# A change to a kernel

A Trainium2 kernel in raw Bass for eight cores. Each change is traced through the code before it is run; then its result is given, and at the end why.

## The inputs

From the reference program:

~~~python
D_MODEL = 1024
BATCH = 4
SEQ = 4096
DEPTH = 1
GRID_W = 64
HEAD_DIM = 64
D_ATTN = D_MODEL // 2
N_Q_HEADS = D_ATTN // HEAD_DIM
N_KV_HEADS = 2
Q_PER_KV = N_Q_HEADS // N_KV_HEADS
D_KV = N_KV_HEADS * HEAD_DIM
Q_BLOCK = 128
ROPE_THETA = 10000.0
AXIS_DIM = HEAD_DIM // 2
N_FREQ = AXIS_DIM // 2
D_LRU = D_MODEL // 2
LRU_BLOCKS = 8
LRU_BLOCK_W = D_LRU // LRU_BLOCKS
LRU_C = 8.0
CONV_W = 4
CONV_PAD = (2, 1)
N_DIR = 2
D_MIX = D_ATTN + D_LRU
D_IN = D_ATTN + 2 * D_KV + 2 * D_LRU
D_FF = 4 * D_MODEL
D_PLE = 256
NORM_EPS = 1e-6
def setup_inputs(seed: int = 0) -> dict:
    key = jax.random.key(seed)
    ks = jax.random.split(key, 24)
    f32 = jnp.float32
    nrm = lambda k, shape, s: jax.random.normal(k, shape, f32) * s
    gain = lambda k, shape: 1.0 + 0.02 * jax.random.normal(k, shape, f32)
    u = jax.random.uniform(ks[12], (DEPTH, N_DIR, D_LRU), f32, 0.9, 0.999)
    a0 = u ** (1.0 / LRU_C)
    lam = jnp.log(a0) - jnp.log1p(-a0)
    return {
        "x": nrm(ks[0], (BATCH, SEQ, D_MODEL), 1.0),
        "p": nrm(ks[1], (DEPTH, BATCH, SEQ, D_PLE), 1.0),
        "mix_norm": gain(ks[2], (DEPTH, D_MODEL)),
        "w_in": nrm(ks[3], (DEPTH, D_MODEL, D_IN), D_MODEL ** -0.5),
        "q_norm": gain(ks[4], (DEPTH, HEAD_DIM)),
        "k_norm": gain(ks[5], (DEPTH, HEAD_DIM)),
        "conv_w": nrm(ks[6], (DEPTH, CONV_W, D_LRU), CONV_W ** -0.5),
        "conv_b": nrm(ks[7], (DEPTH, D_LRU), 0.01),
        "lru_wa": nrm(ks[8], (DEPTH, N_DIR, LRU_BLOCKS, LRU_BLOCK_W, LRU_BLOCK_W), LRU_BLOCK_W ** -0.5),
        "lru_ba": nrm(ks[9], (DEPTH, N_DIR, D_LRU), 0.01),
        "lru_wx": nrm(ks[10], (DEPTH, N_DIR, LRU_BLOCKS, LRU_BLOCK_W, LRU_BLOCK_W), LRU_BLOCK_W ** -0.5),
        "lru_bx": nrm(ks[11], (DEPTH, N_DIR, D_LRU), 0.01),
        "lru_lambda": lam,
        "attn_out_norm": gain(ks[13], (DEPTH, D_ATTN)),
        "lru_out_norm": gain(ks[14], (DEPTH, D_LRU)),
        "w_out": nrm(ks[15], (DEPTH, D_MIX, D_MODEL), D_MIX ** -0.5),
        "mlp_norm": gain(ks[16], (DEPTH, D_MODEL)),
        "w_up": nrm(ks[17], (DEPTH, D_MODEL, D_FF), D_MODEL ** -0.5),
        "w_down": nrm(ks[18], (DEPTH, D_FF, D_MODEL), D_FF ** -0.5),
        "ple_norm": gain(ks[19], (DEPTH, D_MODEL)),
        "w_ple_gate": nrm(ks[20], (DEPTH, D_MODEL, D_MODEL), D_MODEL ** -0.5),
        "w_ple_proj": nrm(ks[21], (DEPTH, D_PLE, D_MODEL), D_PLE ** -0.5),
        "final_norm": gain(ks[22], (D_MODEL,)),
    }
~~~

## The kernel

This version passes the check below. Parts that the changes do not touch are left out, as marked.

~~~python
import numpy as np
import concourse.bass as bass
import concourse.mybir as mybir
from concourse.bass_utils import run_bass_kernel_spmd
F32 = mybir.dt.float32
BF16 = mybir.dt.bfloat16
ALU = mybir.AluOpType
AF = mybir.ActivationFunctionType
AX = mybir.AxisListType
D = 1024
S_FULL = 4096
TOK = 2048
D_IN = 1792
# ... lines 14 to 18 left out
P_MIX, P_MLP, P_PLE, P_CONV, P_CONVB, P_LBA, P_LBX, P_LAM, P_AG, P_LG, P_FG = 0, 8, 16, 24, 44, 48, 56, 64, 72, 76, 80
M_NB, M_TMP, M_THI, M_TLO, M_HBA, M_HBX, M_HCL = 16, 17, 24, 44, 64, 72, 80
class T:
# ... lines 22 to 28 left out
    def c(self, lo, hi, p0=0, np_=128):
        return self.v(lo, [[1, hi - lo]], p0, np_)
    def full(self):
        return self.c(0, self.ncols)
    def rev(self, off, n):
        return self.v(off + n - 1, [[-1, n]])
class Place:
    def __init__(self, nc, at, end):
        self.nc, self.at, self.end = nc, at, end
    def take(self, name, ncols, dt):
        t = T(self.nc, name, ncols, dt, self.at)
        self.at += (ncols * (4 if dt == F32 else 2) + 63) // 64 * 64
        assert self.at <= self.end, (name, self.at, self.end)
        return t
class Count:
    def __init__(self, sem):
        self.sem, self.n = sem, 0
    def on(self, inst):
        inst.then_inc(self.sem, 1)
# ... lines 48 to 125 stand in the diff
def last_use(w):
    k, i = divmod(w, 20)
    p = PIECES[i]
    return USE[(p[0], k) + p[1:]]
def build_program():
# ... lines 131 to 145 left out
    w_in_v = w_in.rearrange("(c p) n -> p c n", p=128)
    xT_v = xT_d.rearrange("(c p) n -> p c n", p=128)
    out_v = out_d.rearrange("(c p) n -> p c n", p=128)
    END = 229344
    K = Place(nc, 16512, END)
# ... lines 151 to 154 left out
    prm = K.take("prm", 96, F32)
# ... lines 156 to 162 left out
    GX = [K.take(f"GX{i}", TOK, BF16) for i in range(4)]
    PT = [K.take(f"PT{i}", 1024, BF16) for i in range(4)]
    dn = [K.take(f"dn{i}", 512, F32) for i in range(2)]
    y0_at = K.at
    y0 = [K.take(f"y0{i}", 512, F32) for i in range(4)]
    ysq_at = K.at
    ysq = [K.take(f"ysq{i}", 512, BF16) for i in range(4)]
    WP = K.take("WP", 2048, BF16)
    r0 = K.at
# ... lines 172 to 179 stand in the diff
    winf = A.take("winf", 8 * 1024, BF16)
    GCq = [A.take(f"GCq{i}", 256, F32) for i in range(2)]
    GSq = [A.take(f"GSq{i}", 256, F32) for i in range(2)]
    GCk = [A.take(f"GCk{i}", 256, F32) for i in range(2)]
    GSk = [A.take(f"GSk{i}", 256, F32) for i in range(2)]
# ... lines 185 to 200 left out
    wsf = [A4.take(f"wsf{c}", 1024, F32) for c in range(8)]
    C = Place(nc, c0, END)
# ... lines 203 to 215 stand in the diff
    rlt = [T(nc, f"rlt{i}", 512, F32, xcb_at + i * 2048) for i in range(2)]
    AT = T(nc, "AT", 32 * 512, BF16, r0)
# ... lines 218 to 231 left out
    def PS(bank, off, dims, p0=0, np_=128):
        st = psf.ap[0][0]
        return bass.AP(psf.tensor, psf.offset + p0 * st + bank * 512 + off, [[st, np_]] + [list(d) for d in dims])
    def PSB(bank, off, dims, p0=0, np_=128):
# ... lines 236 to 251 stand in the diff
    s_qk, s_exp, s_pv, s_ud, s_ua, s_y0, s_ysq = (sem("s_qk"), sem("s_exp"), sem("s_pv"), sem("s_ud"), sem("s_ua"),
                                                  sem("s_y0"), sem("s_ysq"))
    s_fp, s_fa, s_fd = sem("s_fp"), sem("s_fa"), sem("s_fd")
    s_dg, s_gelu, s_xcb, s_aa, s_a2, s_sqt, s_scan, s_yl, s_ylq, s_rl, s_yln = (
        sem("s_dg"), sem("s_gelu"), sem("s_xcb"), sem("s_aa"), sem("s_a2"), sem("s_sqt"), sem("s_scan"), sem("s_yl"),
        sem("s_ylq"), sem("s_rl"), sem("s_yln"))
    d_cv = [sem(f"d_cv{i}") for i in range(20)]
    d_ring, d_hx, d_pb, d_out = [sem(f"d_ring{i}") for i in range(N_RING)], sem("d_hx"), sem("d_pb"), sem("d_out")
# ... lines 260 to 263 left out
    def fm_before(blk):
        return 8 * blk if blk <= 4 else 32 + 4 * (blk - 4)
    with nc.Block() as block:
        @block.sync
        def _(e):
            def tabs(blk):
                sl, gl = blk % 2, blk * 512
                if blk >= 2:
                    e.wait_ge(s_tab, blk - 1)
                e.dma_start(out=tabC[sl].v(0, [[64, 4], [1, 64]]),
                            in_=ropeC[gl:gl + 512, :].rearrange("(t p) f -> p t f", p=128)).then_inc(d_tab[sl], 16)
                e.dma_start(out=tabS[sl].v(0, [[64, 4], [1, 64]]),
                            in_=ropeS[gl:gl + 512, :].rearrange("(t p) f -> p t f", p=128)).then_inc(d_tab[sl], 16)
            e.dma_start(out=prm.full(), in_=prm_d[:, :]).then_inc(d_prm, 16)
            e.dma_start(out=gq.full(), in_=gqk.partition_broadcast(128)).then_inc(d_prm, 16)
            for c in range(8):
# ... lines 280 to 286 stand in the diff
                if tb:
                    e.wait_ge(s_fd, EMPTIED[USE["out", tb - 1, 7]][1])
                e.dma_start(out=HX.v(0, [[512, 8], [1, 512]]),
                            in_=xT_v[:, :, tb * 512:(tb + 1) * 512]).then_inc(d_hx, 16)
            def stores(tb):
                for d in range(8):
# ... lines 293 to 299 stand in the diff
                if tb == 0:
                    e.wait_ge(d_cv[i], 16)
                if w >= N_RING:
                    e.wait_ge(s_fp, last_use(w - N_RING) + 1)
# ... lines 304 to 311 left out
        def _(e):
# ... lines 313 to 316 left out
            def square(out, in_):
                return e.tensor_tensor(out=out, in0=in_, in1=in_, op=ALU.mult)
# ... lines 319 to 322 left out
            e.wait_ge(q.sem, q.n)
            q.on(e.affine_select(out=identf.full(), in_=identf.full(), pattern=[[-1, 128]],
                                 compare_op=ALU.not_equal, fill=1.0, base=0, channel_multiplier=1))
            e.wait_ge(q.sem, q.n)
            e.tensor_copy(out=identb.full(), in_=identf.full()).then_inc(s_const, 1)
            for i in range(8):
                i_ = e.memset(VX[i].v(64, [[192, 4], [1, 64]]), 1.0)
# ... lines 330 to 365 stand in the diff
                    i_ = square(ylq[tb % 2].c(cc * 512, (cc + 1) * 512), YLF[cc].c(tb * 512, (tb + 1) * 512))
                i_.then_inc(s_ylq, 1)
            def y_sq(u):
                if u >= 4:
                    e.wait_ge(s_fp, USE["assq", u // 4 - 1] + 1)
                e.wait_ge(s_y0, u + 1)
                square(ysq[u % 4].full(), y0[u % 4].full()).then_inc(s_ysq, 1)
# ... lines 373 to 386 left out
            def down(tb, d, part):
                if part == 3:
                    if d == 0:
                        e.wait_ge(s_fp, USE["hssq", tb, 0] + 1)
                    e.wait_ge(s_h2, 8 * tb + d + 1)
                    h_sq(d)
            def proj(tb, d):
                if d == 0:
                    e.wait_ge(s_fp, USE["hssq", tb, 1] + 1)
# ... lines 396 to 405 stand in the diff
                if u[0] in todo:
                    todo[u[0]](*u[1:])
        @block.tensor
        def _(e):
# ... lines 410 to 416 stand in the diff
                    i_ = mm(PS(6, 0, [[1, 512]]), ones.full(), sqx.c(c * 512, (c + 1) * 512), c == 0, c == 7)
                i_.then_inc(s_ssq, 1)
            def cols(blk):
                e.wait_ge(s_l, blk + 1)
                for i in range(4):
                    i_ = mm(PS(6, i, [[1, 1]]), lb[blk % 2].c(i * 128, (i + 1) * 128, np_=1), onef.c(0, 1, np_=1), True, True)
                i_.then_inc(s_cpe, 1)
# ... lines 424 to 430 left out
                        e.transpose(out=PSB(7, g * 128, [[1, 128]]), in_=qr.c(g * 128, (g + 1) * 128), identity=identb.full())
                e.transpose(out=PSB(7, 512, [[1, 128]]), in_=qr.c(512, 640), identity=identb.full()).then_inc(s_qt, 1)
# ... lines 433 to 438 stand in the diff
                    i_ = mm(PS(4 + n % 2, 0, [[1, 512]]), winf.c(c * 1024 + j * 128, c * 1024 + (j + 1) * 128),
                            xT[blk % 3].c(c * 512, (c + 1) * 512), c == 0, c == 7)
                i_.then_inc(s_fm, 1)
            def qkv(t):
                blk, i = t // 4, t % 4
                x_, b0 = xT[blk % 3], (t % 2) * 2
                if i == 0:
                    e.wait_ge(d_xT[blk % 3], 16 * (blk // 3 + 1))
# ... lines 447 to 449 left out
                for c in range(8):
                    if t == 0:
                        e.wait_ge(s_winq, c + 1)
                    if own(blk):
                        mm(PS(b0, 0, [[1, 512]]), x_.c(c * 512 + i * 128, c * 512 + (i + 1) * 128),
                           winq.c(c * 768, c * 768 + 512), c == 0, c == 7)
                    i_ = mm(PS(b0 + own(blk), 0, [[1, 256]]), x_.c(c * 512 + i * 128, c * 512 + (i + 1) * 128),
                            winq.c(c * 768 + 512, c * 768 + 768), c == 0, c == 7)
# ... lines 458 to 468 stand in the diff
                    fm_group(blk, 2 * i, n + 2 * i)
# ... lines 470 to 477 stand in the diff
            def qk(n):
                qb, g, kt = n // 128, (n // 32) % 4, n % 32
                if n >= 2:
                    e.wait_ge(s_exp, n - 1)
                for h2 in range(2):
                    i_ = mm(PS(2 * (n % 2) + h2, 0, [[1, 512]]),
                            KT[kt // 4].c((kt % 4) * 128, (kt % 4 + 1) * 128, p0=64 * h2, np_=64),
                            QT[qb].c(g * 512, (g + 1) * 512, p0=64 * h2, np_=64), True, True)
                i_.then_inc(s_qk, 1)
            def pv(n):
                u, kt = n // 32, n % 32
                e.wait_ge(s_exp, n + 1)
                if kt == 0 and u >= 1:
                    e.wait_ge(s_ud, 2 * u)
                    e.wait_ge(s_ua, 2 * u)
                for h2 in range(2):
                    vo = (kt % 4) * 192 + 64 * h2
                    i_ = mm(PS(4 + h2, 0, [[1, 512]]), VX[kt // 4].c(vo, vo + 128),
# ... lines 496 to 519 stand in the diff
                e.wait_ge(s_ylq, tb + 1)
                for cc in range(4):
                    i_ = mm(FB(u), ones.full(), ylq[tb % 2].c(cc * 512, (cc + 1) * 512), cc == 0, cc == 3)
                i_.then_inc(s_fp, 1)
            def assq(tb):
# ... lines 525 to 547 left out
            def hssq(tb, k):
# ... lines 549 to 554 left out
            def up(tb, j):
# ... lines 556 to 564 left out
            def down(tb, d, part):
# ... lines 566 to 577 left out
            def pgate(tb, d):
# ... lines 579 to 587 left out
            def proj(tb, d):
# ... lines 589 to 595 left out
                i_.then_inc(s_fp, 1)
            todo = {"conv": conv, "gate": gate, "lssq": lssq, "assq": assq, "out": out, "hssq": hssq, "up": up,
                    "down": down, "pgate": pgate, "proj": proj}
            e.wait_ge(s_qke, 32)
            e.wait_ge(s_fme, 48)
            e.wait_ge(s_vx, 32)
# ... lines 602 to 620 stand in the diff
        def _(e):
            q = Count(q_act)
            def act(out, in_, func, **kw):
                return e.activation(out=out, in_=in_, func=func, **kw)
            loaded = []
            def table(*names):
                if not loaded or loaded[-1] not in names:
                    e.preload_act_table_set(TABLES[names[0]])
                    loaded.append(names[0])
# ... lines 630 to 635 left out
            def squares(blk, half):
                if half == 0:
                    e.wait_ge(d_xT[blk % 3], 16 * (blk // 3 + 1))
                    if blk:
                        e.wait_ge(s_ssq, blk)
                for c in range(4 * half, 4 * half + 4):
                    i_ = act(sqx.c(c * 512, (c + 1) * 512), xT[blk % 3].c(c * 512, (c + 1) * 512), AF.Square)
                if half:
                    i_.then_inc(s_sqx, 1)
            def logs(blk):
                e.wait_ge(s_ssq, blk + 1)
                if blk >= 2:
                    e.wait_ge(s_cpe, blk - 1)
                    e.wait_ge(s_fme, fm_before(blk - 1))
                act(lb[blk % 2].full(), PS(6, 0, [[1, 512]]), AF.Ln, scale=1.0 / D, bias=EPS).then_inc(s_l, 1)
                e.wait_ge(s_l, blk + 1)
                act(sb[blk % 2].full(), lb[blk % 2].full(), AF.Exp, scale=-0.5).then_inc(s_s, 1)
            def columns(blk):
                e.wait_ge(s_cpe, blk + 1)
                act(colS[blk % 2].full(), PS(6, 0, [[1, 4]]), AF.Exp, scale=-0.5)
                act(colE[blk % 2].full(), PS(6, 0, [[1, 4]]), AF.Exp, bias=float(np.log(EPS))).then_inc(s_col, 1)
            def part1(t):
# ... lines 658 to 660 left out
                so, lo = (0, 0) if o else (512, 8)
# ... lines 662 to 667 left out
                act(VX[blk].v(i * 192, [[128, 2], [1, 64]]), PS(b0, vo, [[64, 2], [1, 64]]), AF.Copy,
                    scale=colS[blk % 2].c(i, i + 1)).then_inc(s_vx, 1)
                e.wait_ge(s_ss, t + 1)
                q.on(act(sstb[k].c(10 + lo, 20), sstb[k].c(lo, 10), AF.Ln, scale=1.0 / 64, bias=colE[blk % 2].c(i, i + 1)))
                e.wait_ge(q.sem, q.n)
                act(sstb[k].c(20 + lo, 30), sstb[k].c(10 + lo, 20), AF.Exp, scale=-0.5).then_inc(s_srt, 1)
            def part2(t):
                blk, i = t // 4, t % 4
                e.wait_ge(s_qt, t + 1)
# ... lines 677 to 682 stand in the diff
                e.wait_ge(d_wsq[c], 16)
# ... lines 684 to 704 stand in the diff
                if n >= 4:
                    e.wait_ge(s_pv, n - 3)
                table("tanh", "ln")
                act(PT[n % 4].full(), PS(2 * (n % 2), 0, [[1, 1024]]), AF.Exp, scale=SCALE,
                    bias=misc.c(M_NB, M_NB + 1)).then_inc(s_exp, 1)
            def sums_out(u):
                e.wait_ge(s_pv, 32 * u + 32)
                if u >= 4:
                    e.wait_ge(s_yan, 4 * (u // 4))
                if u >= 2:
# ... lines 715 to 742 stand in the diff
                e.wait_ge(s_fp, USE[u] + 1)
                if tb >= 2:
                    e.wait_ge(s_yln, 4 * (tb - 1))
                act(rlt[tb % 2].full(), FB(u), AF.Ln, scale=1.0 / 512, bias=EPS).then_inc(s_fa, 1)
                e.wait_ge(s_fa, EMPTIED[USE[u]][1])
                act(rlt[tb % 2].full(), rlt[tb % 2].full(), AF.Exp, scale=-0.5).then_inc(s_rl, 1)
            def root(u, ri, scale, power):
                e.wait_ge(s_fp, USE[u] + 1)
# ... lines 751 to 753 left out
            def assq(tb):
# ... lines 755 to 760 left out
            def hssq(tb, k):
# ... lines 762 to 769 left out
            def up(tb, j):
# ... lines 771 to 775 left out
            def h_bf(gcol, d):
                act(hb.c(d * 512, (d + 1) * 512), H.c(d * 512, (d + 1) * 512), AF.Copy,
                    scale=prm.c(gcol + d, gcol + d + 1)).then_inc(s_hb, 1)
            def out_after(tb, d):
                if d == 0 and tb:
                    e.wait_ge(s_fp, USE["pgate", tb - 1, 7] + 1)
                e.wait_ge(s_fd, EMPTIED[USE["out", tb, d]][1])
                h_bf(P_MLP, d)
            def down_after(tb, d, part):
                if part == 3:
                    e.wait_ge(s_h2, 8 * tb + d + 1)
                    h_bf(P_PLE, d)
            def pgate_after(tb, d):
# ... lines 789 to 805 stand in the diff
                        after[before[0]](*before[1:])
                    before = u
        @block.vector
        def _(e):
            q = Count(q_dve)
            def tt(out, in0, in1, op):
                return e.tensor_tensor(out=out, in0=in0, in1=in1, op=op)
            def ts(out, in0, s1, op0):
                return e.tensor_scalar(out=out, in0=in0, scalar1=s1, scalar2=None, op0=op0)
            def stt(out, in0, scalar, in1, op0, op1):
                return e.scalar_tensor_tensor(out=out, in0=in0, scalar=scalar, in1=in1, op0=op0, op1=op1)
            def sync(inst):
                e.wait_ge(q.sem, q.on(inst))
# ... lines 819 to 831 left out
            def tabs(blk):
                sl = blk % 2
# ... lines 834 to 840 left out
            def part1(t):
                blk, i, k = t // 4, t % 4, t % 2
                o, sl = own(blk), blk % 2
# ... lines 844 to 865 left out
                n_ = q.on(tt(t2.v(512, [[64, 2], [32, 2], [1, 32]]), qn.v(576, [[-64, 2], [32, 2], [1, 32]]),
# ... lines 867 to 869 left out
                e.wait_ge(q.sem, n_)
                if o:
                    tt(qr.v(0, [[32, 2], [64, 8], [1, 32]]), sq_.v(0, [[256, 2], [32, 8], [1, 32]]),
                       t2.v(0, [[256, 2], [32, 8], [1, 32]]), ALU.add)
                tt(qr.v(512, [[32, 2], [64, 2], [1, 32]]), sq_.v(512, [[64, 2], [32, 2], [1, 32]]),
                   t2.v(512, [[64, 2], [32, 2], [1, 32]]), ALU.add).then_inc(s_qr, 1)
            def fm_out(blk, j, n):
# ... lines 877 to 891 stand in the diff
            tabs(0)
            for t in range(32):
# ... lines 894 to 896 left out
                part1(t)
                n = fm_before(blk)
                if own(blk):
                    fm_out(blk, 2 * i, n + 2 * i)
# ... lines 901 to 908 stand in the diff
                e.tensor_copy(out=y0[u % 4].c(0, 512, np_=64), in_=PS(4, 0, [[1, 512]], np_=64)).then_inc(s_ud, 1)
            def recip(u, k):
                if k == 0:
                    e.wait_ge(s_ua, 2 * u + 2)
                    e.wait_ge(s_ud, 2 * u + 2)
                q.on(e.reciprocal(out=dn[u % 2].c(k * 128, (k + 1) * 128), in_=dn[u % 2].c(k * 128, (k + 1) * 128)))
# ... lines 915 to 960 stand in the diff
            def assq(tb):
# ... lines 962 to 964 left out
                for g in range(4):
                    stt(yan[g].full(), y0[g].full(), prm.c(P_AG + g, P_AG + g + 1), rr[0].full(), ALU.mult,
                        ALU.mult).then_inc(s_yan, 1)
# ... lines 968 to 979 left out
            def down(tb, d, part):
# ... lines 981 to 992 left out
            def pgate(tb, d):
# ... lines 994 to 1001 left out
            def proj(tb, d):
# ... lines 1003 to 1008 left out
            def hssq(tb, k):
                if k == 2:
                    e.wait_ge(s_r, 4 * tb + 4)
                    e.wait_ge(s_h3, 8 * tb + 8)
                    for d in range(8):
                        stt(ot[d].full(), h(d), prm.c(P_FG + d, P_FG + d + 1), rr[1].full(), ALU.mult, ALU.mult).then_inc(s_o, 1)
            todo = {"conv": conv, "gmul": gmul, "scan": scan, "comb": comb, "lssq": lssq, "assq": assq, "out": out,
# ... lines 1016 to 1032 stand in the diff
                if before and before[0] in after:
                    after[before[0]](*before[1:])
                before = u
    return nc
def _rope_tables_local(t):
# ... lines 1038 to 1040 left out
    col = (pos % 64).astype(np.float32)
# ... lines 1042 to 1046 left out
    C = np.concatenate([cs.reshape(S_FULL, 32), cs.reshape(S_FULL, 32)], axis=1)
# ... lines 1048 to 1058 left out
def prep_inputs(inp):
# ... lines 1060 to 1076 left out
    cols = np.concatenate([qcols, kcols, np.arange(640, D_IN)])
# ... lines 1078 to 1105 left out
    for t in range(2):
# ... lines 1107 to 1112 left out
        prm = np.zeros((128, 96), np.float32)
# ... lines 1114 to 1116 left out
        for cc in range(4):
# ... lines 1118 to 1129 left out
        wbd = np.zeros((16, 128, 128), np.float32)
# ... lines 1131 to 1166 left out
~~~

## The check

Each version is built for the chip and then run in the instruction-level simulator with its race detector on. The run must end, and the outputs must be finite and agree with the reference within bounds. A version can fail by a data race, a semaphore race, a deadlock, NaN or inf, wrong values, a read of memory that it has not written, or a refusal by the build. The simulator fills memory that was never written with NaN and refuses most reads of bytes that still belong to an earlier tile.

## Change 1, to the kernel above

~~~diff
--- before.py
+++ after.py
@@ -48,78 +48,79 @@
         self.n += 1
         return self.n
 NIT = 512
-GATES = [(cc, e, sl) for cc in range(4) for e, sl in ((1, 0), (1, 1), (1, 0), (1, 1), (0, 1), (0, 0))]
-CONVS = [(0, 3, 0), (0, 2, 1)]
-for cc_ in range(4):
-    CONVS += [(cc_, 1, 0), (cc_, 0, 1)] + ([(cc_ + 1, 3, 0), (cc_ + 1, 2, 1)] if cc_ < 3 else [])
+def place_of(cc, p):
+    i = (7 - p) % 4
+    return i if cc % 2 == 0 else 3 - i
+CONVS = [(cc_, 7 - i_, place_of(cc_, 7 - i_)) for cc_ in range(4) for i_ in range(8)]
+GATES = [(cc_, 1, 7 - i_, place_of(cc_, 7 - i_)) if i_ < 8 else (cc_, 0, i_ - 8, place_of(cc_, i_ - 8))
+         for cc_ in range(4) for i_ in range(12)]
+CONV_OF = [g_ // 12 * 8 + (g_ % 12 if g_ % 12 < 8 else 15 - g_ % 12) for g_ in range(48)]
+N_SET = 9
+ROOTS = 6
+def reader_before(n):
+    first = min(g for g in range(48) if CONV_OF[g] == n)
+    return max([g for g in range(first) if GATES[g][3] == CONVS[n][2]] + [-1])
 def lru_units():
-    us = []
-    def conv(n):
-        us.extend(("conv", n, half) for half in range(2))
-    def gate(g):
-        us.extend(("gate", g, ty, half) for ty in range(2) for half in range(2))
-        us.append(("gmul", g))
-    def roots(g):
-        us.append(("sqrt", g))
-        us.extend([("scan", g), ("scan", g + 1)])
-    conv(0)
-    conv(1)
-    us.append(("gelu",))
-    for cc in range(4):
-        g = cc * 6
-        gate(g)
-        gate(g + 1)
-        conv(cc * 4 + 2)
-        conv(cc * 4 + 3)
-        roots(g)
-        gate(g + 2)
-        gate(g + 3)
-        roots(g + 2)
-        gate(g + 4)
-        gate(g + 5)
-        if cc < 3:
-            conv(cc * 4 + 4)
-            conv(cc * 4 + 5)
-        roots(g + 4)
-        us.append(("comb", cc))
+    us = [("conv", n) for n in range(3)]
+    convs, roots = 3, 0
+    for g in range(48):
+        us.append(("gate", g, 0))
+        if convs < 32 and CONV_OF[min(g + 3, 47)] == convs:
+            us.append(("conv", convs))
+            convs += 1
+        us += [("gate", g, 1), ("gmul", g)]
+        if g == 47 or (g % ROOTS == 0 and g):
+            us.append(("sqrt", roots, roots + ROOTS))
+            for k in range(roots, roots + ROOTS):
+                us.append(("scan", k))
+                if k % 12 >= 8:
+                    us.append(("comb", k // 12, k % 12 - 8))
+            roots += ROOTS
     us.extend(("lssq", tb) for tb in range(4))
     return us
 def tail_units(tb):
-    us = [("assq", tb)]
+    us = [("assq", tb), ("gap", 4.3)]
     us += [("out", tb, d) for d in range(8)]
-    us += [("hssq", tb, 0)]
-    us += [("up", tb, j) for j in range(32)]
+    us += [("gap", 1.5)]
+    us += [("up", tb, j) for j in range(4)] + [("hssq", tb, 0)] + [("up", tb, j) for j in range(4, 32)]
     us += [("down", tb, d, part) for d in range(8) for part in range(4)]
-    us += [("hssq", tb, 1), ("pgate", tb, 0)]
+    us += [("gap", 3.0), ("hssq", tb, 1), ("pgate", tb, 0)]
     for d in range(1, 8):
         us += [("pgate", tb, d), ("proj", tb, d - 1)]
-    us += [("proj", tb, 7), ("hssq", tb, 2)]
+    us += [("proj", tb, 7), ("gap", 2.5), ("hssq", tb, 2)]
     return us
-COST = {"conv": 1.5, "gate": 0.97, "gmul": 0.0, "sqrt": 4.8, "scan": 0.0, "comb": 0.5, "gelu": 2.0, "lssq": 2.0,
+COST = {"conv": 0.75, "gate": 0.9, "gmul": 0.0, "sqrt": 6.2, "scan": 0.0, "comb": 0.0, "lssq": 2.0,
         "assq": 0.86, "out": 1.72, "hssq": 1.72, "up": 1.72, "down": 1.72, "pgate": 1.72, "proj": 0.43}
 EMPTIES = {"conv": "d", "gate": "a", "lssq": "a", "assq": "a", "out": "d", "hssq": "a", "up": "a", "down": "d",
            "pgate": "d", "proj": "d"}
-WINDOWS = [(lru_units(), 0, 122)] + [(tail_units(tb), 128 * (tb + 1) + 6, min(128 * (tb + 2) + 6, NIT)) for tb in range(3)]
-SLOTS = [[] for _ in range(NIT)]
+PAIRS = NIT // 2
+THIRD = tail_units(2)
+CUT = THIRD.index(("down", 2, 6, 0))
+WINDOWS = [(lru_units(), 0, 61), (tail_units(0), 67, 131), (tail_units(1), 131, 195), (THIRD[:CUT], 195, 256)]
+SLOTS = [[] for _ in range(PAIRS)]
 for us_, lo_, hi_ in WINDOWS:
-    tot_, sum_ = sum(COST[u_[0]] for u_ in us_), 0.0
-    for u_ in us_:
-        SLOTS[min(hi_ - 1, lo_ + int((hi_ - lo_) * sum_ / tot_))].append(u_)
-        sum_ += COST[u_[0]]
-LAST = tail_units(3)
+    costs_ = [u_[1] if u_[0] == "gap" else COST[u_[0]] for u_ in us_]
+    tot_, sum_ = sum(costs_), 0.0
+    for u_, c_ in zip(us_, costs_):
+        if u_[0] != "gap":
+            SLOTS[min(hi_ - 1, lo_ + int((hi_ - lo_) * sum_ / tot_))].append(u_)
+        sum_ += c_
+LAST = [u_ for u_ in THIRD[CUT:] + tail_units(3) if u_[0] != "gap"]
 UNITS = [u_ for s_ in SLOTS for u_ in s_] + LAST
-USE, EMPTIED = {}, []
-for u_ in UNITS:
+USE, EMPTIED, BANK, USE_BEFORE = {}, [], [], []
+for i_, u_ in enumerate(UNITS):
     if u_[0] in EMPTIES:
         if u_[0] == "down" and u_[3]:
             USE[u_] = USE[u_[:3] + (0,)]
             continue
-        USE[u_] = len(EMPTIED)
+        USE[u_] = k_ = len(EMPTIED)
         e_ = EMPTIES[u_[0]]
         EMPTIED.append((e_, 1 + sum(1 for x_, _ in EMPTIED if x_ == e_)))
-GATE_POS = {u_[1]: i_ for i_, u_ in enumerate(UNITS) if u_[0] == "gmul"}
-CONV_POS = {u_[1]: i_ for i_, u_ in enumerate(UNITS) if u_[0] == "conv"}
-CONV_OF = [max(n_ for n_ in CONV_POS if CONVS[n_][2] == GATES[g_][2] and CONV_POS[n_] < GATE_POS[g_]) for g_ in range(24)]
+        if i_ < len(UNITS) - len(LAST):
+            BANK.append(6 + k_ % 2)
+        else:
+            BANK.append((6, 7, 0, 1, 2, 3)[k_ % 6])
+        USE_BEFORE.append(max([j_ for j_ in range(k_) if BANK[j_] == BANK[k_]] + [-1]))
 PIECES = [("out", 3), ("out", 7)] + [("up", 4 * s_ + 3) for s_ in range(8)] + [("down", d_, 3) for d_ in range(8)] + [
     ("pgate", 3), ("pgate", 7)]
 N_RING = 3
@@ -172,8 +173,9 @@
     A = Place(nc, r0, END)
     XR = [A.take(f"XR{i}", 4100, BF16) for i in range(4)]
     c0 = A.at
+    xT = [None, None, A.take("xT2", 8 * 512, BF16)]
+    A.at += 6144
     sqx = A.take("sqx", 8 * 512, BF16)
-    xT = [None, None, A.take("xT2", 8 * 512, BF16)]
     xT[0] = A.take("xT0", 8 * 512, BF16)
     xT[1] = A.take("xT1", 8 * 512, BF16)
     winq = A.take("winq", 8 * 768, BF16)
@@ -203,13 +205,13 @@
     dg = C.take("dg", 40 * 128, BF16)
     wbd = C.take("wbd", 16 * 128, BF16)
     xc_at = C.at
-    xc = [C.take(f"xc{i}", 1024, F32) for i in range(2)]
+    xc = [C.take(f"xc{i}", 512, F32) for i in range(4)]
     xcb_at = C.at
-    xcb = [C.take(f"xcb{i}", 1024, BF16) for i in range(2)]
-    LR = [C.take(f"lr{i}", 1024, F32) for i in range(4)]
-    LA = [C.take(f"la{i}", 1024, F32) for i in range(4)]
-    LI = [C.take(f"li{i}", 1024, F32) for i in range(4)]
-    HF = [C.take(f"HF{i}", 1024, F32) for i in range(2)]
+    xcb = [C.take(f"xcb{i}", 512, BF16) for i in range(4)]
+    LR = [C.take(f"lr{i}", 512, F32) for i in range(N_SET)]
+    LA = [C.take(f"la{i}", 512, F32) for i in range(N_SET)]
+    LI = [C.take(f"li{i}", 512, F32) for i in range(N_SET)]
+    HF = [C.take(f"HF{i}", 512, F32) for i in range(2)]
     HB = C.take("HB", 2048, F32)
     YLF = [T(nc, f"YLF{i}", TOK, F32, r0 + i * 8256) for i in range(4)]
     ylq = [T(nc, f"ylq{i}", 4 * 512, BF16, xc_at + i * 4096) for i in range(2)]
@@ -236,16 +238,17 @@
         st = psb.ap[0][0]
         return bass.AP(psb.tensor, psb.offset + p0 * st + bank * 1024 + off, [[st, np_]] + [list(d) for d in dims])
     def FB(u):
-        return PS(6 + USE[u] % 2, 0, [[1, 512]])
+        return PS(BANK[USE[u]], 0, [[1, 512]])
     def sem(name):
         return nc.alloc_semaphore(name)
     d_prm, d_wbd, d_wp = sem("d_prm"), sem("d_wbd"), sem("d_wp")
-    d_wsq, d_wsf = [sem(f"d_wsq{c}") for c in range(8)], [sem(f"d_wsf{c}") for c in range(8)]
+    d_wsq, d_wsf, d_wsg = ([sem(f"d_wsq{c}") for c in range(8)], [sem(f"d_wsf{c}") for c in range(8)],
+                           [sem(f"d_wsg{c}") for c in range(8)])
     d_xT, d_tab = [sem(f"d_xT{i}") for i in range(3)], [sem(f"d_tab{i}") for i in range(2)]
     s_const, s_pads, s_lam, s_msc, s_winq, s_winf = (sem("s_const"), sem("s_pads"), sem("s_lam"), sem("s_msc"),
                                                      sem("s_winq"), sem("s_winf"))
     q_act, q_dve, q_pool = sem("q_act"), sem("q_dve"), sem("q_pool")
-    s_sqx, s_ssq, s_l, s_s, s_cpe, s_col = sem("s_sqx"), sem("s_ssq"), sem("s_l"), sem("s_s"), sem("s_cpe"), sem("s_col")
+    s_sqx, s_sqp, s_ssq, s_l, s_s, s_cpe, s_col = sem("s_sqx"), sem("s_sqp"), sem("s_ssq"), sem("s_l"), sem("s_s"), sem("s_cpe"), sem("s_col")
     s_tab, s_qkv, s_sq, s_vx, s_ss, s_srt, s_qn, s_qr = (sem("s_tab"), sem("s_qkv"), sem("s_sq"), sem("s_vx"),
                                                          sem("s_ss"), sem("s_srt"), sem("s_qn"), sem("s_qr"))
     s_qt, s_qke, s_fm, s_fme = sem("s_qt"), sem("s_qke"), sem("s_fm"), sem("s_fme")
@@ -280,7 +283,9 @@
                 e.dma_start(out=wsq[c].full(), in_=w_in_v[:, c, 0:768]).then_inc(d_wsq[c], 16)
             tabs(0)
             for c in range(8):
-                e.dma_start(out=wsf[c].full(), in_=w_in_v[:, c, 768:D_IN]).then_inc(d_wsf[c], 16)
+                e.dma_start(out=wsf[c].c(0, 512), in_=w_in_v[:, c, 768:1280]).then_inc(d_wsf[c], 16)
+            for c in range(8):
+                e.dma_start(out=wsf[c].c(512, 1024), in_=w_in_v[:, c, 1280:D_IN]).then_inc(d_wsg[c], 16)
             for blk in range(1, 8):
                 tabs(blk)
             def x_load(tb):
@@ -293,7 +298,7 @@
                     e.wait_ge(s_o, 8 * tb + d + 1)
                     e.dma_start(out=out_v[:, d, tb * 512:(tb + 1) * 512], in_=ot[d].full()).then_inc(d_out, 16)
             e.wait_ge(s_yln, 16)
-            e.wait_ge(s_scan, 24)
+            e.wait_ge(s_scan, 48)
             x_load(0)
             for w in range(80):
                 tb, i = divmod(w, 20)
@@ -330,36 +335,41 @@
             i_.then_inc(s_const, 1)
             e.wait_ge(s_winq, 8)
             x_load(1)
+            e.wait_ge(s_winf, 16)
             x_load(2)
-            e.wait_ge(s_winf, 8)
             for i in range(4):
                 e.memset(XR[i].c(0, 2), 0.0)
                 e.memset(XR[i].c(4098, 4100), 0.0).then_inc(s_pads, 1)
+            def squares(blk):
+                e.wait_ge(d_xT[blk % 3], 16 * (blk // 3 + 1))
+                e.wait_ge(s_ssq, blk)
+                for c in range(8):
+                    i_ = square(sqx.c(c * 512, (c + 1) * 512), xT[blk % 3].c(c * 512, (c + 1) * 512))
+                i_.then_inc(s_sqp, 1)
             for blk in range(3, 8):
                 e.wait_ge(s_fm, fm_before(blk - 2))
                 x_load(blk)
+                if blk >= 6:
+                    squares(blk - 1)
             e.wait_ge(s_fm, fm_before(6))
-            e.wait_ge(s_ssq, 8)
             e.dma_start(out=wbd.v(0, [[128, 16], [1, 128]]), in_=wbd_d.rearrange("(k p) m -> p k m", p=128)).then_inc(d_wbd, 16)
+            squares(7)
             e.wait_ge(s_tab, 8)
             e.dma_start(out=WP.full(), in_=w_proj[:, :]).then_inc(d_wp, 16)
             for i in range(20):
                 e.dma_start(out=wbf_d[i * 128:(i + 1) * 128, :], in_=wst_d[i * 128:(i + 1) * 128, :]).then_inc(d_cv[i], 16)
-            def conv(n, half):
-                cc, tb, slot = CONVS[n]
-                if half == 0:
-                    return
-                e.wait_ge(s_fd, EMPTIED[USE["conv", n, 1]][1])
-                if n >= 2:
-                    g = max(g for g in range(24) if CONV_OF[g] < n and GATES[g][2] == slot)
-                    e.wait_ge(s_fp, USE["gate", g, 1, 1] + 1)
+            def conv(n):
+                slot = CONVS[n][2]
+                e.wait_ge(s_fd, EMPTIED[USE["conv", n]][1])
+                if reader_before(n) >= 0:
+                    e.wait_ge(s_fp, USE["gate", reader_before(n), 1] + 1)
                 e.tensor_copy(out=xcb[slot].full(), in_=xc[slot].full()).then_inc(s_xcb, 1)
             def gmul(g):
                 e.wait_ge(s_aa, g + 1)
-                square(LR[g % 4].full(), LA[g % 4].full()).then_inc(s_a2, 1)
+                square(LR[g % N_SET].full(), LA[g % N_SET].full()).then_inc(s_a2, 1)
             def lssq(tb):
                 if tb == 0:
-                    e.wait_ge(s_yl, 4)
+                    e.wait_ge(s_yl, 16)
                 if tb >= 2:
                     e.wait_ge(s_fp, USE["lssq", tb - 2] + 1)
                 for cc in range(4):
@@ -396,10 +406,10 @@
                 e.wait_ge(s_h3, 8 * tb + d + 1)
                 h_sq(d)
             todo = {"conv": conv, "gmul": gmul, "lssq": lssq, "out": out, "down": down, "proj": proj}
-            for n in range(NIT + 8):
-                if n >= 37 and (n - 37) % 32 == 0:
-                    y_sq((n - 37) // 32)
-                for u in SLOTS[n] if n < NIT else []:
+            for m in range(PAIRS + 3):
+                if m >= 18 and (m - 18) % 16 == 0:
+                    y_sq((m - 18) // 16)
+                for u in SLOTS[m] if m < PAIRS else []:
                     if u[0] in todo:
                         todo[u[0]](*u[1:])
             for u in LAST:
@@ -410,7 +420,10 @@
             def mm(out, lhsT, rhs, start, stop):
                 return e.matmul(out, lhsT=lhsT, rhs=rhs, start=start, stop=stop)
             def ssq(blk):
-                e.wait_ge(s_sqx, blk + 1)
+                if blk < 5:
+                    e.wait_ge(s_sqx, blk + 1)
+                else:
+                    e.wait_ge(s_sqp, blk - 4)
                 if blk:
                     e.wait_ge(s_col, blk)
                 for c in range(8):
@@ -433,6 +446,8 @@
             def fm_group(blk, j, n):
                 if n == 0:
                     e.wait_ge(s_winf, 8)
+                if n == 4:
+                    e.wait_ge(s_winf, 16)
                 if n >= 2:
                     e.wait_ge(s_fme, n - 1)
                 for c in range(8):
@@ -458,11 +473,12 @@
                 i_.then_inc(s_qkv, 1)
             e.wait_ge(s_const, 1)
             ssq(0)
-            cols(0)
             for t in range(32):
                 blk, i = t // 4, t % 4
                 qkv(t)
-                if blk < 7 and i == 2:
+                if i == 0:
+                    cols(blk)
+                if blk < 7 and i == 3:
                     ssq(blk + 1)
                 n = fm_before(blk)
                 if own(blk):
@@ -470,8 +486,6 @@
                     fm_group(blk, 2 * i + 1, n + 2 * i + 1)
                 else:
                     fm_group(blk, i, n + i)
-                if blk < 7 and i == 3:
-                    cols(blk + 1)
                 if t >= 1:
                     qk_transpose(t - 1)
             qk_transpose(31)
@@ -496,24 +510,24 @@
                             PT[n % 4].c(512 * h2, 512 * h2 + 512), kt == 0, kt == 31)
                 i_.then_inc(s_pv, 1)
             def bank_free(k):
-                if k >= 2:
-                    by, n = EMPTIED[k - 2]
+                if USE_BEFORE[k] >= 0:
+                    by, n = EMPTIED[USE_BEFORE[k]]
                     e.wait_ge(s_fa if by == "a" else s_fd, n)
-            def conv(n, half):
-                cc, tb, slot = CONVS[n]
-                u = ("conv", n, half)
+            def conv(n):
+                cc, p, slot = CONVS[n]
+                u = ("conv", n)
                 bank_free(USE[u])
                 for k in range(10):
-                    o = tb * 1024 + half * 512 + k // 2
+                    o = p * 512 + k // 2
                     i_ = mm(FB(u), dg.c((cc * 10 + k) * 128, (cc * 10 + k + 1) * 128), XR[cc].c(o, o + 512), k == 0, k == 9)
                 i_.then_inc(s_fp, 1)
-            def gate(g, ty, half):
-                cc, d, slot = GATES[g]
-                u = ("gate", g, ty, half)
+            def gate(g, ty):
+                cc, d, p, slot = GATES[g]
+                u = ("gate", g, ty)
                 bank_free(USE[u])
                 e.wait_ge(s_xcb, CONV_OF[g] + 1)
                 k = ((d * 2 + ty) * 4 + cc) * 128
-                mm(FB(u), wbd.c(k, k + 128), xcb[slot].c(half * 512, half * 512 + 512), True, True).then_inc(s_fp, 1)
+                mm(FB(u), wbd.c(k, k + 128), xcb[slot].full(), True, True).then_inc(s_fp, 1)
             def lssq(tb):
                 u = ("lssq", tb)
                 bank_free(USE[u])
@@ -602,19 +616,20 @@
             e.wait_ge(s_qn, 32)
             e.wait_ge(s_col, 8)
             e.wait_ge(s_const, 2)
-            e.wait_ge(s_dg, 1)
+            e.wait_ge(s_dg, 4)
             e.wait_ge(s_pads, 4)
             e.wait_ge(d_wbd, 16)
             qk(0)
-            for n in range(NIT):
-                if n + 1 < NIT:
-                    qk(n + 1)
-                if n >= 1:
-                    pv(n - 1)
-                for u in SLOTS[n]:
+            qk(1)
+            for m in range(PAIRS):
+                if m + 1 < PAIRS:
+                    qk(2 * m + 2)
+                    qk(2 * m + 3)
+                pv(2 * m)
+                pv(2 * m + 1)
+                for u in SLOTS[m]:
                     if u[0] in todo:
                         todo[u[0]](*u[1:])
-            pv(NIT - 1)
             for u in LAST:
                 todo[u[0]](*u[1:])
         @block.scalar
@@ -677,6 +692,12 @@
                 if own(blk):
                     act(QT[blk].v(i * 128, [[512, 4], [1, 128]]), PSB(7, 0, [[128, 4], [1, 128]]), AF.Copy)
                 act(KT[blk].c(i * 128, (i + 1) * 128), PSB(7, 512, [[1, 128]]), AF.Copy).then_inc(s_qke, 1)
+            def gelu():
+                e.wait_ge(s_fme, fm_before(4))
+                table("gelu")
+                for cc in range(4):
+                    act(GX[cc].full(), GX[cc].full(), AF.Gelu).then_inc(s_gelu, 1)
+                table("ln")
             squares(0, 0)
             squares(0, 1)
             for c in range(8):
@@ -684,21 +705,27 @@
                 act(winq.c(c * 768, (c + 1) * 768), wsq[c].full(), AF.Copy, scale=prm.c(P_MIX + c, P_MIX + c + 1)).then_inc(s_winq, 1)
             logs(0)
             columns(0)
-            for c in range(8):
-                e.wait_ge(d_wsf[c], 16)
-                act(winf.c(c * 1024, (c + 1) * 1024), wsf[c].full(), AF.Copy, scale=prm.c(P_MIX + c, P_MIX + c + 1)).then_inc(s_winf, 1)
+            for part, d_ws in ((0, d_wsf), (1, d_wsg)):
+                for c in range(8):
+                    e.wait_ge(d_ws[c], 16)
+                    act(winf.c(c * 1024 + part * 512, c * 1024 + part * 512 + 512), wsf[c].c(part * 512, part * 512 + 512),
+                        AF.Copy, scale=prm.c(P_MIX + c, P_MIX + c + 1)).then_inc(s_winf, 1)
+                if part == 0:
+                    part1(0)
             for t in range(32):
                 blk, i = t // 4, t % 4
-                part1(t)
-                if blk < 7:
-                    if i < 2:
-                        squares(blk + 1, i)
-                    elif i == 2:
-                        logs(blk + 1)
+                if i == 0 and t:
+                    columns(blk)
+                if t:
+                    part1(t)
+                if blk < 4 and i >= 2:
+                    squares(blk + 1, i - 2)
+                if blk < 7 and i == 3:
+                    logs(blk + 1)
                 if t >= 1:
                     part2(t - 1)
-                if blk < 7 and i == 3:
-                    columns(blk + 1)
+                if t == 19:
+                    gelu()
             part2(31)
             def exp(n):
                 e.wait_ge(s_qk, n + 1)
@@ -715,28 +742,24 @@
                     e.wait_ge(s_y0, u - 1)
                 act(dn[u % 2].c(0, 512, p0=64, np_=64), PS(5, 0, [[1, 512]], np_=64), AF.Copy).then_inc(s_ua, 1)
                 act(y0[u % 4].c(0, 512, p0=64, np_=64), PS(5, 0, [[1, 512]], p0=64, np_=64), AF.Copy).then_inc(s_ua, 1)
-            def gelu():
-                table("gelu")
-                for cc in range(4):
-                    act(GX[cc].full(), GX[cc].full(), AF.Gelu).then_inc(s_gelu, 1)
-            def gate(g, ty, half):
-                cc, d, slot = GATES[g]
-                u, k, col = ("gate", g, ty, half), g % 4, d * 4 + cc
-                if g >= 4:
-                    e.wait_ge(s_scan, g - 3)
+            def gate(g, ty):
+                cc, d, p, slot = GATES[g]
+                u, k, col = ("gate", g, ty), g % N_SET, d * 4 + cc
+                if g >= N_SET:
+                    e.wait_ge(s_scan, g - N_SET + 1)
                 e.wait_ge(s_fp, USE[u] + 1)
                 table("tanh")
-                act((LR, LI)[ty][k].c(half * 512, half * 512 + 512), FB(u), AF.Tanh, scale=0.5,
+                act((LR, LI)[ty][k].full(), FB(u), AF.Tanh, scale=0.5,
                     bias=misc.c((M_HBA, M_HBX)[ty] + col, (M_HBA, M_HBX)[ty] + col + 1)).then_inc(s_fa, 1)
-                if ty and half:
-                    e.wait_ge(s_fa, EMPTIED[USE["gate", g, 0, 1]][1])
+                if ty:
+                    e.wait_ge(s_fa, EMPTIED[USE["gate", g, 0]][1])
                     act(LA[k].full(), LR[k].full(), AF.Exp, scale=misc.c(M_HCL + col, M_HCL + col + 1),
                         bias=misc.c(M_HCL + col, M_HCL + col + 1)).then_inc(s_aa, 1)
-            def sqrt(g):
+            def sqrt(lo, hi):
                 table("sqrt")
-                for k in (g, g + 1):
+                for k in range(lo, hi):
                     e.wait_ge(s_a2, k + 1)
-                    act(LR[k % 4].full(), LR[k % 4].full(), AF.Sqrt, scale=-1.0, bias=1.0).then_inc(s_sqt, 1)
+                    act(LR[k % N_SET].full(), LR[k % N_SET].full(), AF.Sqrt, scale=-1.0, bias=1.0).then_inc(s_sqt, 1)
             def lssq(tb):
                 u = ("lssq", tb)
                 table("ln")
@@ -789,17 +812,18 @@
                 e.wait_ge(s_fd, EMPTIED[USE["pgate", tb, d]][1])
                 table("tanh")
                 act(gz[d % 2].full(), gz[d % 2].full(), AF.Tanh, scale=0.5).then_inc(s_gz, 1)
-            todo = {"gelu": gelu, "gate": gate, "sqrt": sqrt, "lssq": lssq, "assq": assq, "hssq": hssq, "up": up}
+            todo = {"gate": gate, "sqrt": sqrt, "lssq": lssq, "assq": assq, "hssq": hssq, "up": up}
             after = {"out": out_after, "down": down_after, "pgate": pgate_after}
-            e.wait_ge(s_fme, 48)
             e.wait_ge(s_msc, 1)
             before = None
-            for n in range(NIT + 1):
-                if n < NIT:
-                    exp(n)
-                if n >= 32 and n % 32 == 0:
-                    sums_out(n // 32 - 1)
-                for u in (SLOTS[n - 1] if n else []) + (LAST if n == NIT else []):
+            for m in range(PAIRS + 1):
+                if m < PAIRS:
+                    exp(2 * m)
+                if m and m % 16 == 0:
+                    sums_out(m // 16 - 1)
+                if m < PAIRS:
+                    exp(2 * m + 1)
+                for u in (SLOTS[m - 1] if m else []) + (LAST if m == PAIRS else []):
                     if u[0] in todo:
                         todo[u[0]](*u[1:])
                     if before and before[0] in after:
@@ -877,15 +901,14 @@
                 e.wait_ge(s_fm, n + 1)
                 e.wait_ge(s_s, blk + 1)
                 if n == 0:
-                    e.wait_ge(s_winf, 8)
+                    e.wait_ge(s_winf, 16)
                     e.wait_ge(s_winq, 8)
                 dst = XR[j].c(2 + blk * 512, 2 + (blk + 1) * 512) if j < 4 else GX[j - 4].c(blk * 512, (blk + 1) * 512)
                 tt(dst, PS(4 + n % 2, 0, [[1, 512]]), sb[blk % 2].full(), ALU.mult).then_inc(s_fme, 1)
-            def diagonals():
+            def diagonals(part):
                 e.wait_ge(s_fm, fm_before(6))
-                e.wait_ge(s_ssq, 8)
                 e.wait_ge(s_const, 1)
-                for k in range(20):
+                for k in range(5 * part, 5 * part + 5):
                     ts(dg.c(2 * k * 128, (2 * k + 1) * 128), identf.full(), misc.c(M_THI + k, M_THI + k + 1), ALU.mult)
                     i_ = ts(dg.c((2 * k + 1) * 128, (2 * k + 2) * 128), identf.full(), misc.c(M_TLO + k, M_TLO + k + 1), ALU.mult)
                 i_.then_inc(s_dg, 1)
@@ -901,8 +924,8 @@
                     fm_out(blk, 2 * i + 1, n + 2 * i + 1)
                 else:
                     fm_out(blk, i, n + i)
-                if t == 28:
-                    diagonals()
+                if 25 <= t < 29:
+                    diagonals(t - 25)
             def sums_out(u):
                 e.wait_ge(s_pv, 32 * u + 32)
                 e.tensor_copy(out=dn[u % 2].c(0, 512, np_=64), in_=PS(4, 0, [[1, 512]], p0=64, np_=64)).then_inc(s_ud, 1)
@@ -915,46 +938,52 @@
                 if k == 3:
                     e.wait_ge(q.sem, q.n)
                     tt(y0[u % 4].full(), y0[u % 4].full(), dn[u % 2].full(), ALU.mult).then_inc(s_y0, 1)
-            def conv(n, half):
-                cc, tb, slot = CONVS[n]
-                u = ("conv", n, half)
+            def conv(n):
+                cc, p, slot = CONVS[n]
+                u = ("conv", n)
                 e.wait_ge(s_fp, USE[u] + 1)
-                if n >= 2:
+                if n >= 4:
                     e.wait_ge(s_xcb, max(m for m in range(n) if CONVS[m][2] == slot) + 1)
                     e.wait_ge(q.sem, q.n)
-                ts(xc[slot].c(half * 512, half * 512 + 512), FB(u), prm.c(P_CONVB + cc, P_CONVB + cc + 1), ALU.add).then_inc(s_fd, 1)
+                ts(xc[slot].full(), FB(u), prm.c(P_CONVB + cc, P_CONVB + cc + 1), ALU.add).then_inc(s_fd, 1)
             def gmul(g):
-                cc, d, slot = GATES[g]
-                e.wait_ge(s_fa, EMPTIED[USE["gate", g, 1, 1]][1])
-                q.on(stt(LI[g % 4].full(), LI[g % 4].full(), 1.0, xc[slot].full(), ALU.add, ALU.mult))
-            SCANS = [(HF[1], 0, 0.0), (HF[0], 0, HF[1].c(0, 1)), (HB, 1024, HF[0].c(0, 1)), (HB, 0, HB.c(1024, 1025)),
-                     (HF[0], 0, 0.0), (HF[1], 0, HF[0].c(1023, 1024))]
+                cc, d, p, slot = GATES[g]
+                k = g % N_SET
+                e.wait_ge(s_fa, EMPTIED[USE["gate", g, 1]][1])
+                q.on(stt(LI[k].full(), LI[k].full(), 1.0, xc[slot].full(), ALU.add, ALU.mult))
             def scan(g):
-                d, k = GATES[g][1], g % 4
-                hout, ho, init = SCANS[g % 6]
+                cc, d, p, slot = GATES[g]
+                k = g % N_SET
+                if d == 1:
+                    hout, ho = (HF[p % 2], 0) if p >= 4 else (HB, p * 512)
+                    init = 0.0 if p == 7 else HF[(p + 1) % 2].c(0, 1) if p >= 3 else HB.c(p * 512 + 512, p * 512 + 513)
+                else:
+                    hout, ho = HF[p % 2], 0
+                    init = HF[(p - 1) % 2].c(511, 512) if p else 0.0
                 e.wait_ge(s_sqt, g + 1)
                 e.wait_ge(q.sem, q.n)
                 sync(stt(LI[k].full(), LI[k].full(), 0.5, LR[k].full(), ALU.mult, ALU.mult))
                 if g:
                     e.wait_ge(s_scan, g)
+                if g >= 12:
+                    e.wait_ge(s_yl, 4 * (g // 12 - 1) + 4 if d else 4 * (g // 12) + max(p - 1, 0))
                 if d == 0:
-                    o_, a_, u_ = hout.c(ho, ho + 1024), LA[k].full(), LI[k].full()
+                    o_, a_, u_ = hout.c(ho, ho + 512), LA[k].full(), LI[k].full()
                 else:
-                    o_, a_, u_ = hout.rev(ho, 1024), LA[k].rev(0, 1024), LI[k].rev(0, 1024)
+                    o_, a_, u_ = hout.rev(ho, 512), LA[k].rev(0, 512), LI[k].rev(0, 512)
                 e.tensor_tensor_scan(out=o_, data0=a_, data1=u_, initial=init, op0=ALU.mult,
                                      op1=ALU.add).then_inc(s_scan, 1)
-            def comb(cc):
-                e.wait_ge(s_scan, cc * 6 + 6)
-                e.wait_ge(s_gelu, cc + 1)
-                e.wait_ge(s_fp, USE["conv", cc * 4 + 3, 1] + 1)
-                for tb in range(2):
-                    lo, hi = tb * 1024, tb * 1024 + 1024
-                    sync(tt(HF[tb].full(), HF[tb].full(), HB.c(lo, hi), ALU.add))
-                    i_ = tt(YLF[cc].c(lo, hi), HF[tb].full(), GX[cc].c(lo, hi), ALU.mult)
-                i_.then_inc(s_yl, 1)
-                e.wait_ge(s_yl, cc + 1)
+            def comb(cc, p):
+                e.wait_ge(s_scan, cc * 12 + p + 9)
+                if p == 0:
+                    e.wait_ge(s_gelu, cc + 1)
+                    e.wait_ge(s_fp, USE["conv", cc * 8 + 7] + 1)
+                lo, hi = p * 512, p * 512 + 512
+                sync(tt(HB.c(lo, hi), HF[p % 2].full(), HB.c(lo, hi), ALU.add))
+                tt(YLF[cc].c(lo, hi), HB.c(lo, hi), GX[cc].c(lo, hi), ALU.mult).then_inc(s_yl, 1)
             def lssq(tb):
                 e.wait_ge(s_rl, tb + 1)
+                e.wait_ge(s_yl, 16)
                 for cc in range(4):
                     stt(GX[cc].c(tb * 512, (tb + 1) * 512), YLF[cc].c(tb * 512, (tb + 1) * 512),
                         prm.c(P_LG + cc, P_LG + cc + 1), rlt[tb % 2].full(), ALU.mult, ALU.mult).then_inc(s_yln, 1)
@@ -1016,17 +1045,18 @@
                     "down": down, "pgate": pgate, "proj": proj, "hssq": hssq}
             after = {"up": up_after}
             before = None
-            for n in range(NIT + 8):
-                if n >= 32 and n % 32 == 0:
-                    sums_out(n // 32 - 1)
-                for u in SLOTS[n] if n < NIT else []:
+            for m in range(PAIRS + 2):
+                if m and m % 16 == 0:
+                    sums_out(m // 16 - 1)
+                for u in SLOTS[m] if m < PAIRS else []:
                     if u[0] in todo:
                         todo[u[0]](*u[1:])
                     if before and before[0] in after:
                         after[before[0]](*before[1:])
                     before = u
-                if n >= 33 and (n - 33) % 32 < 4:
-                    recip((n - 33) // 32, (n - 33) % 32)
+                if m >= 16 and m % 16 < 2:
+                    recip(m // 16 - 1, 2 * (m % 16))
+                    recip(m // 16 - 1, 2 * (m % 16) + 1)
             for u in LAST:
                 if u[0] in todo:
                     todo[u[0]](*u[1:])
~~~

### Trace

**Step 1. Hunks in order.**
- Module tables: LRU work becomes 32 convs and 48 gates of 512 columns, in four places, `N_SET = 9`, `ROOTS = 6`. Slots become 256 pairs. `BANK` and `USE_BEFORE` are added, and `LAST` uses six banks.
- Layout: xT2 moves to c0, then 6144 spare bytes, then sqx. xc/xcb become 4×512, LR/LA/LI 9×512, HF 2×512.
- Semaphores: `d_wsg`, `s_sqp`.
- Sync: wsf is loaded in halves; `s_scan` 48.
- Pool: `x_load(2)` moves after `s_winf` 16; squares for blocks 5 to 7; new conv/gmul/lssq counts; pair loop.
- PE: ssq/cols order, winf waits, new conv/gate, pair loop.
- ACT: winf halves, gelu at t=19, wait on `s_fme` 48 removed, gate/sqrt, pair loop.
- DVE: diagonals in four parts, scan/comb per piece, pair loop.

**Step 2. Places xc/xcb.** For cc=0, p=7..0 take places 0,1,2,3,0,1,2,3. Gates 8..11 are p=0..3 at places 3,2,1,0, and CONV_OF gives 7,6,5,4, which agrees. Conv 8 (cc=1, p=7) has place 3. Is it emitted before its last reader? It is emitted at g=9, because CONV_OF[12]=8. The last earlier reader of place 3 is g=8, and `reader_before(8)` returns 8. Conv 9 comes at g=10 (place 2, reader 9), conv 10 at g=11 (place 1, reader 10), conv 11 at g=12 (place 0, reader 11). Early on, conv 4 comes at g=1 with reader 0, conv 7 at g=4 with reader 3. Pool waits `s_fp` for that gate. DVE waits `s_xcb` of the previous tenant and `q.sem` for gmul's read of xc. For cc=2, conv 16 has place 0 and reader g=20. Each reader precedes its overwrite.

**Step 3. Gate sets.** Gate g waits `s_scan >= g-8`. Sqrt groups come at g=6 (0..5), 12 (6..11), ..., 42 (36..41), 47 (42..47): 48 in all. Gate 12 needs 4 scans with 6 issued; gate 18 needs 10 with 12 issued; gate 47 needs 39 with 42 issued. Neither a cycle nor an early reuse is there. LR goes tanh, Exp read (`s_aa`), Pool square (`s_a2`), Sqrt (`s_sqt`), then stt under `sync`.

**Step 4. Scan and comb.** Backward p=7..4 alternate HF[1],HF[0]; p=3 starts from HF[0] column 0 and writes HB at 1536; p=2 starts from HB column 1536. Forward p=0 writes HF[0], p=1 starts from HF[0] column 511. Could p=2 overwrite HF[0] before comb(0) has read it? For cc=0 there is no `s_yl` wait, but comb's add is under `sync`, so the read is finished. For cc=1, backward scans wait `s_yl >= 4`, before HB is rewritten. Forward p=3 of cc=1 wants 6, and combs 5, 6 and 7 precede it. Comb waits scan cc*12+p+9, exactly that scan. YLF overwrites XR[cc] after conv cc*8+7 has finished.

**Step 5. Overlays.** dg is 10240 bytes and wbd 4096, 14336 together; xT2 is 8192 plus 6144 spare, 14336. So sqx lies outside both, which is why the `s_ssq` 8 wait can go. Last user of xT2 is block 5: fm groups of block 5 end at count 40, qkv precedes them on PE, and squares(5) precedes ssq(5). `s_fm >= fm_before(6)` is 40, which covers all. Four diagonal parts of 5 make 20, and PE waits `s_dg` 4. ylq (8192) covers xc (8192), written after `s_yl` 16; rlt covers xcb (4096), after PE's lssq.

**Step 6. Space.** C grows by 6144 for the sets, minus 4096 for HF: 2048. A grows by 6144. The deciding takes are left out, so neither total can be formed from these lines.

**Step 7. Squares on Pool.** ACT makes blocks 0..4, Pool 5..7. squares(5) waits d_xT[2]≥32 and `s_ssq` 5, so ssq(4) has read sqx; before it Pool waits `s_fm` 32, reached at t=15, while ssq(5) stands at t=19. squares(6): `s_fm` 36 (t=19), ssq(6) at t=23. squares(7): `s_fm` 40 (t=23), ssq(7) at t=27. `s_sqp` 1, 2, 3 match `blk - 4`. No cycle.

**Step 8. Bank 6 in phase one.** ssq(b+1) waits `s_col` b+1, logs gives `s_l`, cols waits it, columns waits `s_cpe`. PE cols(b) now follows qkv(4b), and ACT columns(b) opens t=4b after part1(4b-1). For block 0, ACT columns(0) precedes part1(0), and PE cols(0) follows qkv(0), which needs only winq and xT as printed; lines 447 to 449 are left out. These waits go round without a circle.

**Step 9. winf halves.** PE groups 0..3 read columns 0..511, waiting for 8; n=4 waits for 16. DVE's first XR write waits 16, after wsf is consumed. ACT makes the second half after part1(0), which needs DVE part1(0), and that precedes fm_out(0). No cycle.

**Step 10. gelu.** It waits `s_fme` 32, all GX writes being in blocks 0..3. The removed 48 wait guarded GX; later ACT writes to C follow `s_fp` of units that PE issues only after its own `s_fme` 48. The table returns to "ln", so the later Ln and Exp are served.

**Step 11. Pair loop.** PE at m=15: qk(32), qk(33), pv(30), pv(31), slots[15]. qk(33) needs exp(31), which stands before slots[14] on ACT. At m=16 ACT runs exp(32), sums_out(0) (needs pv(31)), exp(33), slots[15]. pv(32) waits `s_ud` 2, from DVE's sums_out before slots[16]. Last: sums_out(15) at m=256, recip at 256 and 257 inside 258, y_sq(15) at 258 inside 259. y_sq(4) at m=82 waits assq(0), placed at 67; y_sq(3) at 66 precedes that. assq(1) at 131 follows y_sq(7) at 130; assq(2) at 195 follows 194.

**Step 12. Six banks in LAST.** Banks 0..3 were read by exps; pv(511) waited `s_exp` 512, before any LAST matmul. `USE_BEFORE` finds the previous tenant of each bank, including 6 and 7 from the slots. The Trainium skill's TensorE page says matmuls complete in order, so reuse of AT, hb and yan behind a later `s_fp` is covered. gz[d%2]: proj(d-2) precedes pgate(d) on DVE.

**Step 13. hssq(tb,0) after up 3.** Does up need its root first? ACT's up and DVE's up_after are left out. PE's `s_fp` counts come from USE, so they follow the new order. Pool's down waits hssq(tb,0) by USE. Nothing printed in up reads rr.

**Step 14. Forecast.** No fault was found in the printed lines. The riskiest new access is the early dg and wbd write over xT2 and the spare bytes behind it, closed by `e.wait_ge(s_fm, fm_before(6))` and the exact 14336 bytes. Residual doubt lies in the hidden layout total and the hidden up lines. A pass is forecast.

Verdict before the run: it passes the check (chance of passing: 77 in 100).

### Result

The version deadlocked.

~~~text
DeadlockException: Deadlock detected!
simulate(): machine quiescent with 5 timeline(s) still parked — deadlock:
  Core 0: ACT waits for PE, PE waits for ACT.
  Core 0: ACT is stuck at I-10956 (EventSemaphore, just before kernel.py:639): s_fp (Sem167) is 141 and must be >= 142. PE I-3947 (Matmult, kernel.py:421) would add 1, but comes 8 instructions after I-3939, where PE is stuck; 262 more instructions would add to it.
  Core 0: PE is stuck at I-3939 (EventSemaphore, just before kernel.py:421): s_hb (Sem209) is 7 and must be >= 8. ACT I-10959 (Activation, kernel.py:639) would add 1, but comes 3 instructions after I-10956, where ACT is stuck; 56 more instructions would add to it.
  Core 0: PL is stuck at I-853 (EventSemaphore, just before kernel.py:323): s_y0 (Sem165) is 4 and must be >= 5. DVE I-14111 (TensorTensor, kernel.py:836) would add 1, but comes 26 instructions after I-14085, where DVE is stuck; 11 more instructions would add to it.
  Core 0: DVE is stuck at I-14085 (EventSemaphore, just before kernel.py:836): s_fa (Sem168) is 101 and must be >= 102. ACT I-10957 (Activation, kernel.py:639) would add 1, but comes 1 instruction after I-10956, where ACT is stuck; 142 more instructions would add to it.
  Core 0: SP is stuck at I-288 (EventSemaphore, just before kernel.py:309): s_fp (Sem167) is 141 and must be >= 145. PE I-3947 (Matmult, kernel.py:421) would add 1, but comes 8 instructions after I-3939, where PE is stuck; 262 more instructions would add to it.
~~~

## Trying a fix

ACT's wait is for s_fp 142, which up(0, 0) gives; PE, before that unit's matmuls, waits for s_hb 8. ACT's unit loop runs `todo` of the new unit first and only then `after` of the unit before. `tail_units` now puts up 0 straight behind out 7, where hssq(tb, 0) stood, so `out_after(tb, 7)`, whose `h_bf` gives the eighth s_hb, comes behind ACT's `up`. PE waits for ACT, ACT for PE. DVE, Pool and SP only follow. A repair has to run `out_after` of the last out before ACT's first up. Doing so in ACT's loop keeps hssq behind up 3. The same pair stands in every tail, `LAST` included, and one branch serves all. After down and pgate no unit that ACT's `todo` runs ahead of the hook needs their late hb or gz.

~~~diff
--- before.py
+++ after.py
@@ -825,4 +825,7 @@
                     exp(2 * m + 1)
                 for u in (SLOTS[m - 1] if m else []) + (LAST if m == PAIRS else []):
+                    if before and before[0] == "out" and u[0] == "up":
+                        out_after(*before[1:])
+                        before = None
                     if u[0] in todo:
                         todo[u[0]](*u[1:])
~~~

ACT now waits only for DVE's out 7, which needs nothing later from ACT, then gives s_hb 8, and PE can issue up 0. `before = None` prevents a second call, so the counts stay. No space changes. DVE's 26 instructions up to the next s_y0 fit a wait and one operation per up_after, so likely no root is needed there. Later tails and the six banks of `LAST` have not run yet and may hide another fault. Chance of passing: 83 in 100.

The patched version passed the check.

The run confirms that ACT, with the last `out_after` ahead of its first up, passes all four tails, `LAST` included; the patched version was not run on a chip. The patch cures the fault, and gives up no part of the change. "After down and pgate no unit that ACT's `todo` runs ahead of the hook needs their late hb or gz" guesses at left-out bodies; what shows is `hssq(tb, 1)` standing between down and pgate, and ACT's `todo` holding neither down, pgate nor proj.

## Why change 1 failed

An engine's queue cannot pass its own wait, so what the next unit needs through another engine must stand ahead of that wait; the rule comes from the code and the message. Before the change, `hssq(tb, 0)` stood between out 7 and up 0 and let the hook run in time. A chip would hang too: the Trainium skill's PSUM page calls ScalarE's queue strict FIFO, and semaphore waits bind there alike.

The trace in hindsight. Step 13 went wrong. It asked "Does up need its root first?" and closed with "Nothing printed in up reads rr", examining what the moved unit makes, but not the hook that its old place let run between out 7 and up 0. Step 1 also leaves out the reorder in `tail_units`, and no step walked ACT's `before`/`after` hook.

The printed code pointed to it, though the `up` bodies, with PE's wait for `s_hb`, are left out and only the message shows that wait. `out_after` calls `h_bf(P_MLP, d)`, whose gain column names the MLP that `up` starts; `EMPTIES` gives "up" to "a", so ACT must consume that bank; the loop runs `todo` before `after`. Listing ACT's order after out 7 would have raised the question that the patched version answers.

The deciding counts in steps 7 and 11 hold on recounting.

To carry over. When units are reordered in a loop that runs a unit's follow-up one unit late, write out that engine's instruction order at the moved boundary and check that the next unit does not need, through another engine, what the late follow-up produces.
